# A change to a kernel

A Trainium2 kernel in raw Bass. Each change is traced through the code before it is run; then its result is given, and at the end why.

## The inputs

From the reference program:

~~~python
D_MODEL = 1024
BATCH = 1
SEQ = 256
DEPTH = 2
GRID_W = 64
CTX_LEN = 256
N_EVEN = (DEPTH + 1) // 2
N_ODD = DEPTH // 2
N_MOD = 6
NORM_EPS = 1e-6
ROPE_BASE = 10000.0
Q_BLOCK = 128
NEG_INF = -1e30
A_GROUPS = 4
A_GROUP_DIM = 128
A_WIDTH = A_GROUPS * A_GROUP_DIM
CHUNK = 128
B_HEADS = 4
B_HEAD_DIM = 64
B_WIDTH = B_HEADS * 2 * B_HEAD_DIM
EVEN_IN = 2 * A_WIDTH + 3 * B_WIDTH
C_HEADS = 8
C_HEAD_DIM = 64
C_WIDTH = C_HEADS * C_HEAD_DIM
WIN_H = 8
WIN_W = 16
D_HEADS = 4
D_NOPE = 64
D_ROPE = 32
D_VDIM = 128
Q_LORA = 256
KV_LORA = 128
D_WIDTH = D_HEADS * D_VDIM
ODD_IN = 3 * C_WIDTH + Q_LORA + KV_LORA + D_ROPE
MIX_WIDTH = A_WIDTH + B_WIDTH
D_FF = 2816
N_EXPERTS = 8
TOP_K = 2
D_FF_EXPERT = 3584
kernel_name = 'hybrid_diffusion_trunk'
~~~

The reference program's inputs, by name, type and shape:

~~~text
x: float32 [1, 256, 1024]
c: float32 [1, 1024]
ctx: float32 [1, 256, 1024]
c_ctx: float32 [1024]
w_mod: float32 [2, 1024, 6144]
b_mod: float32 [2, 6144]
norm_g: float32 [2, 4, 1024]
ev_w_in: float32 [1, 1024, 2560]
ev_w_out: float32 [1, 1024, 1024]
sgu_w: float32 [1, 4, 128, 128]
sgu_b: float32 [1, 4, 128]
sgu_g: float32 [1, 512]
diff_lq1: float32 [1, 64]
diff_lk1: float32 [1, 64]
diff_lq2: float32 [1, 64]
diff_lk2: float32 [1, 64]
diff_subln_g: float32 [1, 128]
ffn_w1: float32 [1, 1024, 2816]
ffn_w3: float32 [1, 1024, 2816]
ffn_w2: float32 [1, 2816, 1024]
od_w_in: float32 [1, 1024, 1952]
od_w_out: float32 [1, 1024, 1024]
na_rpb: float32 [1, 8, 15, 31]
mla_gq: float32 [1, 256]
mla_w_uq: float32 [1, 256, 384]
mla_gkv: float32 [1, 128]
mla_w_ukv: float32 [1, 128, 768]
router_w: float32 [1, 1024, 8]
moe_w1: float32 [1, 8, 1024, 3584]
moe_w3: float32 [1, 8, 1024, 3584]
moe_w2: float32 [1, 8, 3584, 1024]
~~~

## The kernel

This version passes the check below. Parts that the changes do not touch are left out, as marked.

~~~python
import math
import numpy as np
import concourse.bass as bass
from concourse import mybir
from contextlib import ExitStack
F32 = mybir.dt.float32
F32R = mybir.dt.float32r
I32 = mybir.dt.int32
U32 = mybir.dt.uint32
ALU = mybir.AluOpType
ACT = mybir.ActivationFunctionType
AX = mybir.AxisListType.X
P = 128
D = 1024
KT = D // P
CTX = 256
TOK = 512
SEQ = 256
# ... lines 19 to 29 left out
NE = 8
FFE = 3584
JE = FFE // 512
UNIT = 2048
NRAW = 6
NSPLIT = 2
NSP_E = 3
CAP = 128
# ... lines 38 to 78 left out
def weight_units(w):
# ... lines 80 to 83 left out
    units = mods(0, 1) + mods(4, 5)
    for s in range(10):
        units.append(("split", "ev", cols(w["ev_w_in"][0], 256 * s)))
# ... lines 87 to 89 left out
        if s == 2:
            units.append(("direct", "sgu", [(0, (4, P), w["sgu_w"][0].rearrange("g p q -> p g q"))]))
        if s >= 6:
            units += mods(2 * s - 4, 2 * s - 2)
    for s in range(4):
        units.append(("split", "evo", cols(w["ev_w_out"][0], 256 * s)))
# ... lines 96 to 103 left out
    units += [("split", "down", [(0, (2, D), down[:, 2 * s:2 * s + 2, :])]) for s in range(FT // 2)]
    units += mods(32, 36)
    od = w["od_w_in"][0]
    for s in OD_ORDER:
        units.append(("split", "od", cols(od, min(256 * s, OD_IN - 256))))
        if s == 1:
            units += mods(36, 40)
        if s == 2:
            units.append(("latent", "latent", [(0, (2, 384), w["mla_w_uq"][0].rearrange("(k p) n -> p k n", p=P)),
                                               (768, (768,), w["mla_w_ukv"][0])]))
# ... lines 114 to 120 stand in the diff
    order = [("a", 0), ("b", 0)]
    for j in range(1, JE):
        order += [("a", j), ("b", j), ("d", j - 1)]
    return order + [("d", JE - 1)]
ORDER = expert_order()
NU = 2 * len(ORDER)
NORM_USES = {"tmp": ("n1", "n2", "n3", "n4", "n5", "n6"), "h": ("n2", "n4", "n6"),
# ... lines 128 to 133 stand in the diff
    ctx = ExitStack()
    with ctx:
        def sb(name, shape, dt=F32):
            return ctx.enter_context(nc.sbuf_tensor(name, shape, dt))
        sems = {}
        def nsem(name, kind, v):
            return S("norm_" + kind), KT * NORM_USES[kind].index(name) + v
        def S(name):
            if name not in sems:
                sems[name] = ctx.enter_context(nc.semaphore(name))
            return sems[name]
        RAW = sb("raw_weights", [P, NRAW, UNIT])
        SPH = sb("split_high", [P, NSPLIT, UNIT], F32R)
        SPL = sb("split_low", [P, NSPLIT, UNIT], F32R)
        X = sb("residual", [P, KT, TOK])
# ... lines 149 to 162 stand in the diff
        BM = sb("b_mod_cols", [P, 96])
        VC = sb("vector_cols", [P, V_ALL])
        SC = sb("silu_c", [P, KT, 32])
        MROW = sb("mod_row_buffers", [P, 2, 512])
# ... lines 167 to 172 stand in the diff
        def ov(a, n, *shape):
            v = OV[:, a:a + n]
            if len(shape) == 2:
                return v.rearrange("p (a b) -> p a b", a=shape[0])
            return v
# ... lines 178 to 192 left out
        HFULL = Y[:, :, 256:512]
        YACC = [Y[:, 2 * i:2 * i + 2, 0:256] for i in range(4)]
        HTH = HH[:, 0:4, :].rearrange("p (t f) n -> p t (f n)", t=2)
        HTL = HL[:, 0:4, :].rearrange("p (t f) n -> p t (f n)", t=2)
        GROW, GE, SIL = [X[:, 2 * c:2 * c + 2, 0:256] for c in range(2)], X[:, 4:6, 0:256], X[:, 6:8, 0:256]
        GDIAG = X[:, 4:8, 0:256].rearrange("p a (b n) -> p a b n", b=2)
        RT = TAB[:, 0, :]
# ... lines 200 to 202 left out
        need, count = [], [0] * NRAW
        release, ns, nd = [], 0, 0
        split_at, direct_at, mod_at = [], [], []
        of = {}
# ... lines 207 to 231 left out
        def raw_of(r):
            return RAW[:, r % NRAW, :]
        def esplit(u):
            g = u % NSP_E
            if g < NSPLIT:
                return SPH[:, g, :], SPL[:, g, :]
            return (HH[:, 4:8, :].rearrange("p a b -> p (a b)"), HL[:, 4:8, :].rearrange("p a b -> p (a b)"))
# ... lines 239 to 262 left out
        N = {
            "n1": norm("n1", KT, ys(0), TOK, D, ("y_evac0", lambda t: t + 1)),
            "n2": norm("n2", KT, xs(0), TOK, D, ("norm_res", lambda t: nsem("n1", "res", t + 1)[1]), bank=4),
            "n3": norm("n3", KT, ys(0), TOK, D, ("ffn_evac", lambda t: t + 1), bank=0),
            "n4": norm("n4", KT, xs(0), TOK, D, ("norm_res", lambda t: nsem("n3", "res", t + 1)[1])),
            "n5": norm("n5", KT, ys(256), SEQ, D, ("y_evac1", lambda t: t + 1), bank=3),
            "n6": norm("n6", KT, xs(256), SEQ, D, ("norm_res", lambda t: nsem("n5", "res", t + 1)[1])),
# ... lines 270 to 317 left out
        def link(dve, ins):
            own_steps[0] += 1
            ins.then_inc(S("vector_step"), 1)
            dve.wait_ge(S("vector_step"), own_steps[0])
        def dve_rstd(dve, n):
            dve.wait_ge(*norm_root(n["name"]))
            dve.reciprocal(n["root"], n["root"]).then_inc(S("norm_recip"), 1)
# ... lines 325 to 345 left out
        def act_modulate(act, n, l, which, c0, full=False):
            a, sh = mod_vectors(l, which)
            nt, wd = n["nt"], n["width"]
            for t in range(nt):
# ... lines 350 to 357 left out
                if not full:
                    act.wait_ge(*nsem(n["name"], "h", t + 1))
                    act.activation(HH[:, t, c0:TOK], HF[:, t % 2, :wd], ACT.Copy).then_inc(S("norm_hh"), 1)
# ... lines 361 to 389 left out
        def act_split(act, s, j):
            r = split_at[s]
            if j == 0:
                act.wait_ge(S(f"raw{r % NRAW}"), need[r])
# ... lines 394 to 415 left out
        def unit_used(s):
            if s in of["down"]:
                d = of["down"].index(s)
                return S("gk_used"), 2 * d + (9 if d == FT // 2 - 1 else 2)
            return S("bank_full"), full_after[s]
# ... lines 421 to 458 left out
        def pe_mod_rows(pe, i, bank):
            r = mod_at[i]
            pe.wait_ge(S(f"raw{r % NRAW}"), need[r])
# ... lines 462 to 516 left out
        def act_mods(act, g0, g1, rows):
            for g in range(g0, g1):
# ... lines 519 to 521 left out
                act.activation(MROW[:, g % 2, :], PS[rows][:, :], ACT.Copy).then_inc(S("mod_rows"), 1)
        def dve_mods(dve, v0, v1, bank):
            l, m0, c0, n = v0 // 6, 8 * (v0 % 6), 16 * (v0 % 6), v1 - v0
            dve.wait_ge(S("mod_turned"), 2 * v1)
            dve.tensor_tensor(MOD[:, l, m0:m0 + 8 * n, :],
                              PS[bank][:, c0:c0 + 16 * n].rearrange("p (m v) -> p m v", v=2),
                              BM[:, 48 * l + m0:48 * l + m0 + 8 * n].rearrange("p (m o) -> p m o", o=1)
                              .to_broadcast([P, 8 * n, 2]), ALU.add).then_inc(S("mod_evac"), n)
            dve.wait_ge(S("mod_evac"), v1)
        def dve_first_pair(dve, g):
# ... lines 532 to 540 left out
            dve.scalar_tensor_tensor(VEC[:, 0, 0, 2 * g:2 * g + 2, :], MOD[:, 0, 8 + 2 * g:10 + 2 * g, :], 1.0, gain,
                                     ALU.add, ALU.mult).then_inc(S("first_affine"), 1)
        def act_first_tiles(act, g):
# ... lines 544 to 555 left out
            act.activation(HH[:, t, :], HF[:, 0, :], ACT.Copy).then_inc(S("norm_hh"), 1)
            act.wait_ge(S("first_odd"), g + 1)
            act.activation(HH[:, t + 1, :], HF[:, 1, :], ACT.Copy).then_inc(S("norm_hh"), 1)
# ... lines 559 to 606 left out
        def pe_attention(pe, a, units, between=lambda i: None):
# ... lines 608 to 640 left out
        def act_attention(act, a, units, between=lambda i: None):
            for i in range(len(units) + 3):
# ... lines 643 to 664 left out
                if i >= 4 and i % 2 == 0 and a == 1:
# ... lines 666 to 668 left out
                    act.activation(HH[dst], src, ACT.Copy).then_inc(S("o_high"), 1)
        def dve_attention(dve, a, units, between=lambda i: None):
            lag = 3 + a
            for i in range(len(units) + lag):
                between(i)
                if i < len(units):
# ... lines 675 to 681 left out
                    if u["bias"]:
                        dve.wait_ge(S("bias_ready"), i + 1)
                        local = PS[2 * (i % 2)][:, CTX:]
                        dve.tensor_tensor(local, local, BT[:, i % 2, :], ALU.add).then_inc(S("biased"), 1)
# ... lines 686 to 690 left out
                if 1 <= i <= len(units):
# ... lines 692 to 697 left out
                    if nm == 2:
                        link(dve, dve.tensor_scalar(PB[:, b + 1, :n], PB[:, b + 1, :n], SM[:, c + 5:c + 6],
                                                    SM[:, 1:2], ALU.mult, ALU.mult))
                        dve.scalar_tensor_tensor(PB[:, b, :n], PB[:, b, :n], SM[:, c + 4:c + 5], PB[:, b + 1, :n],
                                                 ALU.mult, ALU.add).then_inc(S(f"prob{a}"), 1)
# ... lines 703 to 722 left out
        def dve_sgu(dve, g):
# ... lines 724 to 733 left out
            dve.tensor_tensor(U[:, g, :], t1, U[:, g, :], ALU.mult).then_inc(S("sgu_out"), 1)
# ... lines 735 to 739 left out
        def pe_rope(pe, l, ready, tiles=range(8)):
            for i in tiles:
# ... lines 742 to 745 left out
                pe.matmul(PS[4 + i % 2][0:x.shape[0], :SEQ], r, x, start=True, stop=True).then_inc(S(f"rot{l}"), 1)
        def dve_rope(dve, l, tiles=range(8)):
            for i in tiles:
# ... lines 749 to 754 left out
                dve.tensor_tensor(t1, PS[4 + i % 2][0:n, :SEQ], s, ALU.mult).then_inc(S(f"rot_sin{l}"), 1)
                link(dve, dve.tensor_tensor(t2, x, c, ALU.mult))
                dve.wait_ge(S(f"rot_sin{l}"), i + 1)
                dve.tensor_tensor(x, t1, t2, ALU.add).then_inc(S(f"roped{l}"), 1)
# ... lines 759 to 763 left out
        def dve_key_rope(dve):
# ... lines 765 to 768 left out
            dve.tensor_tensor(KROT, t1, t2, ALU.add).then_inc(S("key_roped"), 1)
# ... lines 770 to 776 left out
        def _(sp):
# ... lines 778 to 782 left out
            sp.dma_start(OV[V_C:V_C + 8, P:2 * P], w["c_ctx"].rearrange("(m p) -> m p", p=P)).then_inc(S("rows_in"), 16)
# ... lines 784 to 787 left out
            sp.dma_start(OV[V_GKV:V_GKV + 1, P:2 * P], w["mla_gkv"]).then_inc(S("rows_in"), 16)
            sp.dma_start(OV[V_SUB:V_SUB + 1, P:2 * P], w["diff_subln_g"]).then_inc(S("rows_in"), 16)
# ... lines 790 to 794 left out
            def load(r):
                for off, shape, src in UNITS[r][2]:
# ... lines 797 to 800 left out
                    sp.dma_start(dst, src).then_inc(S(f"raw{r % NRAW}"), 16)
            def expert_load(b, e, u):
# ... lines 803 to 811 left out
                sp.dma_start(dst, src).then_inc(S(f"eraw{u % NRAW}"), 16)
            def experts(b):
                g0 = b * NE * NU
                for u in range(NRAW):
                    if b == 0:
                        sem, v = release[len(UNITS) - NRAW + (u - len(UNITS)) % NRAW]
                        sp.wait_ge(S(sem), v)
                    else:
                        sp.wait_ge(S("e_low"), g0 - NRAW + u + 1)
# ... lines 821 to 826 left out
                for u in range(NU - NRAW):
                    sp.wait_ge(S("e_low"), g0 + (NE - 1) * NU + u + 1)
                    expert_load(b, NE - 1, u + NRAW)
# ... lines 830 to 841 left out
            for r in range(len(UNITS)):
                if r == split_at[of["odo"][2]]:
                    load_bias()
                if r >= NRAW:
                    sem, v = release[r - NRAW]
# ... lines 847 to 849 left out
            sp.wait_ge(S("flag_ready"), 1)
            more = sp.value_load(SM[0:1, 60:61].bitcast(I32))
# ... lines 852 to 859 left out
        def _(pool):
            for i, k in enumerate(("diff_lq1", "diff_lk1", "diff_lq2", "diff_lk2")):
                pool.dma_start(OV[:, 256 + 64 * i:320 + 64 * i], bass.AP(w[k].tensor, 0, [[0, P], [1, 64]]))\
                    .then_inc(S("lambda_in"), 16)
# ... lines 864 to 869 stand in the diff
                mask = CON[:, C_MASK:C_MASK + GRID].rearrange("p (o n) -> p o n", o=1).to_broadcast([P, 4, GRID])
                neg = CON[:, C_NEG:C_NEG + GRID].rearrange("p (o n) -> p o n", o=1).to_broadcast([P, 4, GRID])
                pool.tensor_tensor(b, b, mask, ALU.mult).then_inc(S("masked"), 1)
                pool.wait_ge(S("masked"), i + 1)
                pool.tensor_tensor(b, b, neg, ALU.add).then_inc(S("bias_ready"), 1)
        @block.scalar
        def _(act):
            act.wait_ge(S("consts_in"), 16)
            act.activation(IDR[:, :], ident, ACT.Copy).then_inc(S("ident_r"), 1)
# ... lines 879 to 884 left out
            act.activation(SM[:, 4:6], SM[:, 2:4], ACT.Exp).then_inc(S("lam_exp"), 1)
            act.wait_ge(S("eps"), 1)
            act_table(act, ACT.Sqrt, 47)
            for t in range(TT):
                act.wait_ge(S(f"tokens_in{t // 2}"), 16)
                act.activation(SQUARED0[t], TOKENS[t], ACT.Square, accum_out=SM[:, 8 + t:9 + t])\
                   .then_inc(S("token_sums"), 1)
            act.wait_ge(S("token_sums"), TT)
            act.activation(SM[:, 12:16], SM[:, 8:12], ACT.Sqrt, bias=SM[:, 0:1], scale=1.0 / D)\
               .then_inc(S("token_root"), 1)
            for f in range(1, KT, 2):
                act.wait_ge(S("x_full"), f + 1)
                act.activation(X[:, f, :], PS[f % 4][:, :], ACT.Copy).then_inc(S("x_odd"), 1)
# ... lines 898 to 901 left out
            for g, s in run("ev"):
# ... lines 903 to 922 left out
                if s == 4:
                    act.wait_ge(S("sgu_var"), 1)
                    act.activation(SM[:, 36:40], SM[:, 28:32], ACT.Sqrt, bias=SM[:, 0:1]).then_inc(S("sgu_std"), 1)
            act.wait_ge(*unit_used(of["ev"][-1]))
            for g in range(4):
                act.wait_ge(S("sgu_out"), g + 1)
                act.activation(HH[:, g, :], U[:, g, :], ACT.Copy).then_inc(S("sgu_high"), 1)
# ... lines 930 to 938 left out
            for h in range(4):
                act_mods(act, 8 + h, 9 + h, 5)
                act.wait_ge(S("sub_out"), h + 1)
                act.activation(HH[:, 4 + h, :], OUN[:, h, :], ACT.Copy).then_inc(S("sub_high"), 1)
            for g, s in run("evo"):
                to(g + 1)
                for j in range(2):
                    act.wait_ge(*bank_full(g, j))
                    act.activation(Y[:, 2 * s + j, :], PS[j][:, :], ACT.Copy).then_inc(S("y_evac0"), 1)
# ... lines 948 to 966 left out
            for k in range(FT):
                act.wait_ge(S("g_done"), k + 1)
                if k == 0:
                    act.wait_ge(*unit_used(of["up"][-1]))
                if k >= 4:
                    act.wait_ge(S("gk_used"), k - 3)
                act.activation(HH[:, k % 4, :], G[:, k, :], ACT.Copy).then_inc(S("gk_high"), 1)
# ... lines 974 to 977 left out
            def act_latent(i0, i1):
                for i in range(i0, i1):
                    act.wait_ge(S("mla_full"), i + 1)
                    b = PS[2 + i % 2]
                    if i < 4:
                        act.activation(QD[0:96, i, :], b[0:96, :SEQ], ACT.Copy, scale=SCALE_D).then_inc(S("mla_evac"), 1)
                    elif i < 8:
                        act.activation(KD[0:64, i - 4, :], b[0:64, :], ACT.Copy).then_inc(S("mla_evac"), 1)
                    else:
                        act.activation(VD[:, i - 8, :], b[:, :], ACT.Copy).then_inc(S("mla_evac"), 1)
            for g, p, s in run_od():
# ... lines 989 to 998 left out
                for j in range(2):
# ... lines 1000 to 1004 left out
                    elif s < 4:
                        act.activation(KC[:, 2 * (s - 2) + j, :], b[:, :], ACT.Copy).then_inc(S("od_evac"), 1)
                    elif s < 6:
                        dst = VCT[:, 2 * j:2 * j + 2, 256 * (s - 4):256 * (s - 3)]
                        act.activation(dst, b[:, :].rearrange("p (t n) -> p t n", t=2), ACT.Copy)\
                           .then_inc(S("od_evac"), 1)
                    elif s == 6:
                        act.activation(CQ[:, j, :], b[:, :SEQ], ACT.Copy).then_inc(S("od_evac"), 1)
                    elif j == 0:
                        act.activation(CKV, b[:, :], ACT.Copy).then_inc(S("od_evac"), 1)
                    else:
                        act.activation(KD[64:96, 0, :], b[96:128, :], ACT.Copy).then_inc(S("od_evac"), 1)
                    to(min(g + 2, of["od"][-1]), j)
# ... lines 1018 to 1021 left out
            act.wait_ge(*unit_used(of["odo"][0] - 1))
# ... lines 1023 to 1027 left out
            for g, s in run("odo"):
                to(g + 1)
                for j in range(2):
                    act.wait_ge(*bank_full(g, j))
                    act.activation(Y[:, 2 * s + j, 256:512], PS[j][:, :SEQ], ACT.Copy).then_inc(S("y_evac1"), 1)
                    to(g + 2, j)
                for j in range(2):
                    act_square(act, N["n5"], 2 * s + j)
            act_root(act, N["n5"])
            act_mods(act, 22, 24, 5)
# ... lines 1038 to 1058 stand in the diff
                def xe_high(e, r):
                    act.wait_ge(S("xe_full"), 2 * (NE * b + e) + r + 1)
                    act.activation(XEH[:, 2 * r:2 * r + 2, :, :],
                                   PS[XBANK[r]][:, :].rearrange("p (f e n) -> p f e n", f=2, e=2),
                                   ACT.Copy).then_inc(S("xe_high"), 1)
                def gt_high(e, j):
                    act.wait_ge(S("gt_full"), e * JE + (JE * NE * b + j + 1))
                    act.activation(GTH[:, j % 2, :], PS[6][:, :], ACT.Copy).then_inc(S("gt_high"), 1)
                def ye_high(e):
                    for c in range(2):
# ... lines 1069 to 1072 left out
                        act.activation(YEH[:, 512 * c:512 * c + 512], PS[4 + c][:, :], ACT.Copy)\
                           .then_inc(S("ye_high"), 1)
                def onehot_turned():
                    for i in range(4):
                        act.wait_ge(S("pt_full"), 4 * b + i + 1)
                        act.activation(MPT[:, 2 * i:2 * i + 2, :], PS[CBANK[i]][:, :].rearrange("p (e n) -> p e n", e=2),
# ... lines 1079 to 1084 stand in the diff
                            if b == 0 and e == 0 and u < 2:
                                continue
                            act.wait_ge(S(f"eraw{u % NRAW}"), e * (16 * NU // NRAW)
                                        + (16 * (NE * NU // NRAW) * b + 16 * (u // NRAW + 1)))
                            act.wait_ge(S("e_slots"), e * NU + (g0 + u + 1))
                            act.activation(esplit(u)[0], RAW[:, u % NRAW, :], ACT.Copy).then_inc(S("e_high"), 1)
                            if u == NU - 2 and not last_of_pair(e):
                                gt_high(e, JE - 1)
                        if i == 0:
                            if e >= 1:
                                ye_high(e - 1)
# ... lines 1096 to 1099 left out
                        if kind == "a":
# ... lines 1101 to 1104 left out
                            if j >= 1:
                                gt_high(e, j - 1)
                        if kind == "d" and j == JE - 2 and last_of_pair(e):
                            xe_high(e + 1, 0)
                            xe_high(e + 1, 1)
                            gt_high(e, JE - 1)
                            xe_high(e + 1, 2)
                            xe_high(e + 1, 3)
                ye_high(NE - 1)
# ... lines 1114 to 1132 left out
        def _(dve):
            link(dve, dve.memset(SM[:, :], 0.0))
            dve.memset(SM[:, 0:1], EPS).then_inc(S("eps"), 1)
# ... lines 1136 to 1153 left out
            def even_tile(f):
                dve.wait_ge(S("x_full"), f + 1)
                dve.tensor_copy(X[:, f, :], PS[f % 4][:, :]).then_inc(S("x_even"), 1)
            def scaled_tile(t):
                dve.wait_ge(S("x_odd" if t % 2 else "x_even"), t // 2 + 1)
                dve.tensor_tensor(XN[t], X[:, t, :], PS[6][:, :], ALU.mult).then_inc(S("first_scaled"), 1)
# ... lines 1160 to 1177 left out
            dve.tensor_scalar(SM[:, 45:46], SM[:, 0:1], 1.0, None, ALU.mult).then_inc(S("mod_evac"), 2)
            for g, s in run("ev"):
                to(g + 1)
                if s == 3:
                    dve.wait_ge(S("direct_used"), 1)
# ... lines 1183 to 1208 left out
            dve.wait_ge(*unit_used(of["ev"][-1]))
# ... lines 1210 to 1215 left out
            for b in range(2):
                dve.wait_ge(*norm_root(f"sub{b}"))
                dve.reciprocal(N[f"sub{b}"]["root"], N[f"sub{b}"]["root"]).then_inc(S("norm_recip"), 1)
            for h in range(5):
                if h < 4:
                    b = h // 2
                    dve.wait_ge(S("norm_spread"), N[f"sub{b}"]["index"] + 1)
                    dve.scalar_tensor_tensor(OUN[:, h, :], OUN[:, h, :], SM[:, 24:25], N[f"sub{b}"]["rs"][h % 2],
                                             ALU.mult, ALU.mult).then_inc(S("sub_out"), 1)
# ... lines 1225 to 1240 left out
            for g, s in run("up"):
                to(g + 1)
                if s % 2 == 1:
                    p = s // 2
                    for j in range(2):
                        dve.wait_ge(*bank_full(g, j))
                        dve.wait_ge(S("silu_done"), 2 * p + j + 1)
                        dve.tensor_tensor(G[:, 2 * p + j, :], PS[(4 * p + 2 + j) % 6][:, :],
                                          Y[:, 2 * (p % 2) + j, :], ALU.mult).then_inc(S("g_done"), 1)
# ... lines 1250 to 1299 left out
            for k in range(KT):
                last = dve.tensor_scalar(GDIAG[:, k // 2, k % 2, :], ident, VEC[:, 1, 3, k, 1:2], None, ALU.mult)
            last.then_inc(S("grow_diag"), 1)
            def low_of(u):
                hi, lo = esplit(u)
                dve.tensor_tensor(lo, RAW[:, u % NRAW, :], hi.bitcast(F32), ALU.subtract).then_inc(S("e_low"), 1)
            dve.wait_ge(S("e_high"), 1)
# ... lines 1307 to 1309 left out
            IF = RT[:, 48:64].rearrange("p (t e) -> p t e", t=2)
            EXP, DIF, G1, G2 = RT[:, 64:66], RT[:, 66:68], RT[:, 68:70], RT[:, 70:72]
            SEL = RT[:, 80:96].rearrange("p (t e) -> p t e", t=2)
            GATE = RT[:, 96:112].rearrange("p (t e) -> p t e", t=2)
# ... lines 1314 to 1320 stand in the diff
            for t in range(2):
                last = dve.max(MX[:, t, :], LG[:, t, :])
            link(dve, last)
            for t in range(2):
                last = dve.max_index(IX[:, t, :], MX[:, t, :], LG[:, t, :])
            link(dve, last)
            dve.tensor_tensor(DIF, MX[:, :, 1], MX[:, :, 0], ALU.subtract).then_inc(S("top_diff"), 1)
            link(dve, dve.tensor_copy(IF, IX))
            iota8 = CON[:, C_IOTA:C_IOTA + NE]
            for t in range(2):
                dve.tensor_scalar(T1[:, t, :], iota8, IF[:, t, 0:1], None, ALU.is_equal)
                last = dve.tensor_scalar(T2[:, t, :], iota8, IF[:, t, 1:2], None, ALU.is_equal)
            link(dve, last)
            dve.tensor_tensor(SEL, T1, T2, ALU.add).then_inc(S("selected"), 1)
            for i in range(4):
                f, t = i // 2, i % 2
                dve.wait_ge(S("htok_high"), i + 1)
# ... lines 1338 to 1361 stand in the diff
                    dve.tensor_scalar(POS, POS, -float(CAP), None, ALU.add).then_inc(S("later_slots"), 1)
                    dve.wait_ge(S("later_slots"), 1)
                def xe_low(e, r):
                    dve.wait_ge(S("xe_high"), 2 * (NE * b + e) + r + 1)
                    dve.tensor_tensor(XEL[:, 2 * r:2 * r + 2, :, :],
                                      PS[XBANK[r]][:, :].rearrange("p (f e n) -> p f e n", f=2, e=2),
                                      XEH[:, 2 * r:2 * r + 2, :, :].bitcast(F32), ALU.subtract)\
                       .then_inc(S("xe_low"), 1)
                def onehot(e):
                    for t in range(2):
                        last = dve.tensor_scalar(MP[:, t, e, :], CON[:, C_IOTA:C_IOTA + P], POS[:, t, e:e + 1], None,
# ... lines 1373 to 1376 left out
                if b == 0:
                    dve.wait_ge(S("e_high"), 2)
                    low_of(1)
                for r in range(4):
                    xe_low(0, r)
# ... lines 1382 to 1387 stand in the diff
                        ysl = slice(512 * c, 512 * c + 512)
                        dve.tensor_tensor(YEL[:, ysl], PS[4 + c][:, :], YEH[:, ysl].bitcast(F32), ALU.subtract)\
                           .then_inc(S("ye_low"), 1)
                def gather(e):
                    for r in range(4):
# ... lines 1393 to 1395 left out
                        if b == 0 and e == 0:
                            dve.tensor_scalar(acc, part, GATE[:, t, e:e + 1], None, ALU.mult)\
                               .then_inc(S("comb_done"), 1)
                        else:
                            dve.scalar_tensor_tensor(acc, part, GATE[:, t, e:e + 1], acc, ALU.mult, ALU.add)\
                               .then_inc(S("comb_done"), 1)
                def gt_low(e, j):
                    dve.wait_ge(S("gt_high"), e * JE + (JE * NE * b + j + 1))
                    dve.tensor_tensor(GTL[:, j % 2, :], PS[6][:, :], GTH[:, j % 2, :].bitcast(F32), ALU.subtract)\
                       .then_inc(S("gt_low"), 1)
                for e in range(NE):
                    for i, (kind, j) in enumerate(ORDER):
                        for u in (2 * i, 2 * i + 1):
                            if b == 0 and e == 0 and u < 2:
                                continue
                            dve.wait_ge(S("e_high"), e * NU + (g0 + u + 1))
                            low_of(u)
                            if u == NU - 2 and not last_of_pair(e):
                                gt_low(e, JE - 1)
                        if i == 0:
                            if e >= 1:
                                ye_low(e - 1)
# ... lines 1418 to 1423 left out
                        if kind == "b":
# ... lines 1425 to 1428 left out
                            dve.tensor_tensor(GE, PS[2 * (j % 2) + 1][:, :].rearrange("p (a n) -> p a n", a=2), SIL,
                                              ALU.mult).then_inc(S("ge_free"), 1)
# ... lines 1431 to 1439 left out
            def finish(b):
# ... lines 1441 to 1446 left out
                dve.tensor_tensor(SM[:, 16:18], SM[:, 12:14], SM[:, 14:16], ALU.add).then_inc(S("out_sums"), 1)
# ... lines 1448 to 1450 left out
                for i in range(4):
                    dve.wait_ge(S("out_full"), i + 1)
                    dve.scalar_tensor_tensor(OUTT[:, i, :], OUTT[:, i, :], SM[:, 20 + i // 2:21 + i // 2],
                                             PS[(0, 1, 4, 5)[i]][:, :], ALU.mult, ALU.add).then_inc(S("out_ready"), 1)
# ... lines 1455 to 1464 left out
        def _(pe):
            pe.wait_ge(S("consts_in"), 16)
            pe.wait_ge(S("rows_in"), 8 * 16)
            pe.transpose(PS[0][:, 0:96], OV[0:96, 0:P], CON[0:96, C_ID:C_ID + 96]).then_inc(S("cols_full"), 1)
# ... lines 1469 to 1511 left out
            for g, s in run("ev"):
# ... lines 1513 to 1527 left out
                if s == 3:
                    r = direct_at[0]
                    pe.wait_ge(S(f"raw{r % NRAW}"), need[r])
# ... lines 1531 to 1533 left out
                    last.then_inc(S("direct_used"), 1)
# ... lines 1535 to 1592 left out
            def pe_latent(i0, i1):
                for i in range(i0, i1):
                    if i == 0:
                        pe.wait_ge(S(f"raw{r % NRAW}"), need[r])
# ... lines 1597 to 1649 left out
            for g, s in run("odo"):
# ... lines 1651 to 1655 left out
                pe_sum_pair(pe, N["n5"], s - 1)
            pe_sum_pair(pe, N["n5"], 3)
            pe_mod_rows(pe, 44, 5)
            pe_mod_rows(pe, 45, 5)
            pe_spread(pe, N["n5"])
# ... lines 1661 to 1686 stand in the diff
            pe.matmul(PS[5][:, 8:16], tri, SEL[:, 1, :], start=True, stop=False)
# ... lines 1688 to 1693 stand in the diff
            def experts(b):
                g0 = b * NE * NU
                def turn_onehots():
                    for i in range(4):
                        for e in range(2):
                            for t in range(2):
                                last = pe.matmul(PS[CBANK[i]][:, 256 * e + P * t:256 * e + P * t + P],
                                                 MP[:, t, 2 * i + e, :], IDR[:, :], start=True, stop=True)
                        last.then_inc(S("pt_full"), 1)
                def dispatch(e, r):
                    for f in range(2):
                        n = 0
                        for t in range(2):
                            for half in (HTH, HTL):
                                k = P * (2 * r + f)
                                last = pe.matmul(PS[XBANK[r]][:, 256 * f:256 * f + 256], half[:, t, k:k + P],
                                                 MP[:, t, e:e + 2, :], start=(n == 0), stop=(n == 3))
                                n += 1
# ... lines 1712 to 1718 stand in the diff
                def up(e, i, xkind, j):
                    bank = PS[2 * (j % 2) + (xkind == "b")]
                    for q in range(2):
                        u = 2 * i + q
                        pe.wait_ge(S("e_low"), e * NU + (g0 + u + 1))
                        if i == 0 and e % 2 == 0:
                            pe.wait_ge(S("xe_low"), 2 * (NE * b + e) + 2 * q + 2)
                        hi, lo = esplit(u)
                        for k in range(4):
                            a = slice(512 * k, 512 * k + 512)
                            kk = 4 * q + k
                            last = three(pe, bank[:, :], XEH[:, kk, e % 2, :], XEL[:, kk, e % 2, :], hi[:, a], lo[:, a],
# ... lines 1731 to 1734 left out
                def turn(e, j):
                    pe.wait_ge(S("ge_free"), e * JE + (JE * NE * b + j + 2))
                    if j >= 1:
                        pe.wait_ge(S("gt_low"), e * JE + (JE * NE * b + j))
# ... lines 1739 to 1743 left out
                def down(e, i, j, between=None):
                    pe.wait_ge(S("gt_low"), e * JE + (JE * NE * b + j + 1))
                    for q in range(2):
                        u = 2 * i + q
                        pe.wait_ge(S("e_low"), e * NU + (g0 + u + 1))
                        hi, lo = esplit(u)
                        by_half = e == NE - 1 and j == JE - 1 and q == 1
                        for k, c in ((0, 0), (1, 0), (0, 1), (1, 1)) if by_half else ((0, 0), (0, 1), (1, 0), (1, 1)):
                            kk = 2 * q + k
                            gs = slice(P * kk, P * kk + P)
                            a = slice(D * k + 512 * c, D * k + 512 * c + 512)
                            last = three(pe, PS[4 + c][:, :], GTH[:, j % 2, gs], GTL[:, j % 2, gs], hi[:, a],
# ... lines 1756 to 1763 left out
                def combine(e):
                    for r in range(4):
                        t, c = r % 2, r // 2
                        pe.wait_ge(S("ye_low"), 2 * (NE * b + e) + c + 1)
                        turned, y = MPT[:, e, P * t:P * t + P], slice(512 * c, 512 * c + 512)
                        pe.matmul(PS[CBANK[r]][:, :], turned, YEH[:, y], start=True, stop=False)
                        pe.matmul(PS[CBANK[r]][:, :], turned, YEL[:, y], start=False, stop=True)\
                          .then_inc(S("comb_full"), 1)
                for e in range(NE):
                    for i, (kind, j) in enumerate(ORDER):
                        if kind == "a":
                            if j >= 2:
# ... lines 1776 to 1781 stand in the diff
                            if j == 0 and e == 0:
                                pe.wait_ge(S("onehot"), b + 1)
                                turn_onehots()
                            elif j == 0:
                                combine(e - 1)
                            if j >= 1:
                                turn(e, j - 1)
                        elif kind == "b":
                            up(e, i, "b", j).then_inc(S("e_slots"), 1)
# ... lines 1791 to 1804 left out
            def finish():
                for i in range(4):
                    for k in range(4):
                        src = X[:, 4 * (i % 2) + k, CTX + P * (i // 2):CTX + P * (i // 2) + P]
                        last = pe.transpose(PS[(0, 1, 4, 5)[i]][:, P * k:P * k + P], src, ident)
                    last.then_inc(S("out_full"), 1)
            more = pe.value_load(SM[0:1, 60:61].bitcast(I32))
# ... lines 1812 to 1816 left out
_INS = ["x", "c", "ctx", "c_ctx", "w_mod", "b_mod", "norm_g", "ev_w_in", "ev_w_out", "sgu_w", "sgu_b", "sgu_g",
        "diff_lq1", "diff_lk1", "diff_lq2", "diff_lk2", "diff_subln_g", "ffn_w1", "ffn_w3", "ffn_w2",
        "od_w_in", "od_w_out", "mla_gq", "mla_w_uq", "mla_gkv", "mla_w_ukv", "router_w",
# ... lines 1820 to 1835 left out
~~~

## The check

Each version is built for the chip and then run in the instruction-level simulator with its race detector on. The run must end, and the outputs must be finite and agree with the reference within bounds. A version can fail by a data race, a semaphore race, a deadlock, NaN or inf, wrong values, a read of memory that it has not written, or a refusal by the build. The simulator fills memory that was never written with NaN and refuses most reads of bytes that still belong to an earlier tile. The race detector takes semaphore waits and drains, with what follows from them, as order. Queue order serves between TensorE's matmuls and transposes, except in the row-tile case below; on another engine it does not order a compute instruction's write after an earlier compute instruction's read, whatever the distance. It also counts as data races, when nothing orders them, two engines on one PSUM bank and 32-partition quadrant, reads included; two matmuls from different row tiles of one tiling mode into one bank and quadrant; and two Pool instructions in which different Q7 cores both read or both write the same 16 partitions, the cores being counted from each operand's start partition. A wait on an engine's compute instruction covers its earlier compute instructions. Most reads of SBUF or PSUM bytes last written under another tensor's name are refused, padding included.

## Change 1, to the kernel above

~~~diff
--- before.py
+++ after.py
@@ -114,7 +114,6 @@
     units += mods(40, 44)
     units += [("split", "odo", cols(w["od_w_out"][0], 256 * s)) for s in range(4)]
     units += mods(44, 48)
-    units.append(("direct", "router", [(0, (KT, NE), w["router_w"][0].rearrange("(k p) n -> p k n", p=P))]))
     return units
 NORMS = ["sub0", "sub1", "n1", "n2", "n3", "n4", "cq", "ckv", "n5", "n6"]
 def expert_order():
@@ -128,6 +127,7 @@
              "hh": ("n0", "n2", "n4"), "hl": ("n0", "n2", "n4"), "res": ("n1", "n3", "n5")}
 XBANK = (7, 2, 3, 1)
 CBANK = (6, 7, 2, 3)
+GBANK = (6, 4)
 TBANK = (4, 7)
 OBANK = (5, 6)
 def trunk(nc, w, out):
@@ -149,14 +149,6 @@
         HH = sb("h_high", [P, KT, TOK], F32R)
         HL = sb("h_low", [P, KT, TOK], F32R)
         Y = sb("y", [P, KT, TOK])
-        OVS = ExitStack()
-        OV = OVS.enter_context(nc.sbuf_tensor("overlay", [P, 12288], F32))
-        OVS.close()
-        XEH, XEL = sb("xe_high", [P, KT, 2, CAP], F32R), sb("xe_low", [P, KT, 2, CAP], F32R)
-        GTH, GTL = sb("gt_high", [P, 2, 512], F32R), sb("gt_low", [P, 2, 512], F32R)
-        MP = sb("expert_onehot", [P, 2, NE, CAP], F32R)
-        MPT = sb("expert_onehot_t", [P, NE, SEQ], F32R)
-        YEH, YEL = sb("ye_high", [P, D], F32R), sb("ye_low", [P, D], F32R)
         CON = sb("constants", [P, C_ALL])
         TAB = sb("angles", [P, 4, SEQ])
         IDR = sb("ident_r", [P, P], F32R)
@@ -167,6 +159,15 @@
         MOD = sb("modulation", [P, 2, 48, 2])
         VEC = sb("affine", [P, 2, 4, KT, 2])
         SM = sb("small", [P, 64])
+        RW = sb("router_weights", [P, KT, NE])
+        OVS = ExitStack()
+        OV = OVS.enter_context(nc.sbuf_tensor("overlay", [P, 12288], F32))
+        OVS.close()
+        MP = sb("expert_onehot", [P, 2, NE, CAP], F32R)
+        MPT = sb("expert_onehot_t", [P, NE, SEQ], F32R)
+        XEH, XEL = sb("xe_high", [P, KT, 2, CAP], F32R), sb("xe_low", [P, KT, 2, CAP], F32R)
+        GTH, GTL = sb("gt_high", [P, 2, 512], F32R), sb("gt_low", [P, 2, 512], F32R)
+        YEH, YEL = sb("ye_high", [P, D], F32R), sb("ye_low", [P, D], F32R)
         PS = [ctx.enter_context(nc.psum_tensor(f"bank{i}", [P, 512], F32)) for i in range(8)]
         ident, ones = CON[:, C_ID:C_ID + P], CON[:, C_ONE:C_ONE + P]
         tri = CON[:, C_TRI:C_TRI + P]
@@ -864,6 +865,7 @@
             pool.wait_ge(*nsem("n0", "hl", KT))
             pool.dma_start(TAB[:, :, :].rearrange("p a b -> p (a b)"), w["angles"]).then_inc(S("angles_in"), 16)
             pool.dma_start(SBB, bass.AP(w["sgu_b"].tensor, 0, [[0, P], [1, 512]])).then_inc(S("sgu_b_in"), 16)
+            pool.dma_start(RW[:, :, :], w["router_w"][0].rearrange("(k p) n -> p k n", p=P)).then_inc(S("router_in"), 16)
             for i in range(NB_):
                 pool.wait_ge(S(f"toeplitz{i % 2}"), 32 * (i // 2 + 1))
                 b = BT[:, i % 2, :].rearrange("p (k n) -> p k n", k=4)
@@ -1038,21 +1040,17 @@
             act_squares(act, N["n6"])
             act_root(act, N["n6"])
             act_modulate(act, N["n6"], 1, 1, 256, full=True)
+            act.wait_ge(*unit_used(of["odo"][-1]))
+            for f in range(2):
+                act.wait_ge(S(f"eraw{f}"), 16)
+                act.activation(esplit(f)[0], RAW[:, f, :], ACT.Copy).then_inc(S("e_high"), 1)
+                act.wait_ge(S("htok_full"), f + 1)
+                for t in range(2):
+                    act.activation(HTH[:, t, 512 * f:512 * f + 512], PS[2 * t + f][:, :], ACT.Copy)\
+                       .then_inc(S("htok_high"), 1)
             act_table(act, ACT.Exp, 51)
-            act.wait_ge(*unit_used(of["odo"][-1]))
-            for u in range(2):
-                act.wait_ge(S(f"eraw{u}"), 16)
-                act.activation(esplit(u)[0], RAW[:, u, :], ACT.Copy).then_inc(S("e_high"), 1)
-            for i in range(4):
-                f, t = i // 2, i % 2
-                act.wait_ge(S("htok_full"), f + 1)
-                act.activation(HTH[:, t, 512 * f:512 * f + 512], PS[2 * t + f][:, :], ACT.Copy).then_inc(S("htok_high"), 1)
             act.wait_ge(S("top_diff"), 1)
             act.activation(RT[:, 64:66], RT[:, 66:68], ACT.Exp).then_inc(S("top_exp"), 1)
-            for c in range(2):
-                act.wait_ge(S("grow_full"), c + 1)
-                act.activation(GROW[c], PS[6 + c][:, :].rearrange("p (a n) -> p a n", a=2), ACT.Copy)\
-                   .then_inc(S("grow"), 1)
             act_table(act, ACT.Silu, 52)
             def experts(b):
                 g0 = b * NE * NU
@@ -1079,6 +1077,11 @@
                                        ACT.Copy).then_inc(S("mpt_done"), 1)
                 for r in range(4):
                     xe_high(0, r)
+                if b == 0:
+                    for c in range(2):
+                        act.wait_ge(S("grow_full"), c + 1)
+                        act.activation(GROW[c], PS[GBANK[c]][:, :].rearrange("p (a n) -> p a n", a=2), ACT.Copy)\
+                           .then_inc(S("grow"), 1)
                 for e in range(NE):
                     for i, (kind, j) in enumerate(ORDER):
                         for u in (2 * i, 2 * i + 1):
@@ -1314,7 +1317,7 @@
             T1 = RT[:, 112:128].rearrange("p (t e) -> p t e", t=2)
             T2 = RT[:, 128:144].rearrange("p (t e) -> p t e", t=2)
             POS = RT[:, 144:160].rearrange("p (t e) -> p t e", t=2)
-            dve.wait_ge(S("direct_used"), len(direct_at))
+            dve.wait_ge(S("logits"), 1)
             for t in range(2):
                 last = dve.tensor_copy(LG[:, t, :], PS[4 + t][:, 0:8])
             link(dve, last)
@@ -1338,24 +1341,11 @@
                 dve.tensor_tensor(HTL[:, t, 512 * f:512 * f + 512], PS[2 * t + f][:, :],
                                   HTH[:, t, 512 * f:512 * f + 512].bitcast(F32), ALU.subtract)\
                    .then_inc(S("htok_low"), 1)
-            dve.wait_ge(S("top_exp"), 1)
-            link(dve, dve.tensor_scalar(G1, EXP, 1.0, None, ALU.add))
-            link(dve, dve.reciprocal(G1, G1))
-            link(dve, dve.tensor_tensor(G2, G1, EXP, ALU.mult))
-            for t in range(2):
-                last = dve.tensor_scalar(T1[:, t, :], T1[:, t, :], G1[:, t:t + 1], None, ALU.mult)
-            link(dve, last)
-            for t in range(2):
-                last = dve.scalar_tensor_tensor(GATE[:, t, :], T2[:, t, :], G2[:, t:t + 1], T1[:, t, :],
-                                                ALU.mult, ALU.add)
-            link(dve, last)
             dve.wait_ge(S("positions"), 1)
             link(dve, dve.scalar_tensor_tensor(POS, PS[5][:, 0:16].rearrange("p (t e) -> p t e", t=2), 1.0, SEL,
                                           ALU.add, ALU.mult))
             link(dve, dve.tensor_scalar(POS, POS, -1.0, None, ALU.add))
             link(dve, dve.tensor_reduce(SM[:, 56:57], PS[5][:, 16:24], AX, ALU.max))
-            link(dve, dve.tensor_scalar(SM[:, 57:58], SM[:, 56:57], float(CAP), None, ALU.is_gt))
-            dve.tensor_copy(SM[:, 60:61].bitcast(I32), SM[:, 57:58]).then_inc(S("flag_ready"), 1)
             def experts(b):
                 g0 = b * NE * NU
                 if b:
@@ -1382,6 +1372,20 @@
                 for e in range(2, NE):
                     last = onehot(e)
                 last.then_inc(S("onehot"), 1)
+                if b == 0:
+                    dve.wait_ge(S("top_exp"), 1)
+                    link(dve, dve.tensor_scalar(G1, EXP, 1.0, None, ALU.add))
+                    link(dve, dve.reciprocal(G1, G1))
+                    link(dve, dve.tensor_tensor(G2, G1, EXP, ALU.mult))
+                    for t in range(2):
+                        last = dve.tensor_scalar(T1[:, t, :], T1[:, t, :], G1[:, t:t + 1], None, ALU.mult)
+                    link(dve, last)
+                    for t in range(2):
+                        last = dve.scalar_tensor_tensor(GATE[:, t, :], T2[:, t, :], G2[:, t:t + 1], T1[:, t, :],
+                                                        ALU.mult, ALU.add)
+                    link(dve, last)
+                    link(dve, dve.tensor_scalar(SM[:, 57:58], SM[:, 56:57], float(CAP), None, ALU.is_gt))
+                    dve.tensor_copy(SM[:, 60:61].bitcast(I32), SM[:, 57:58]).then_inc(S("flag_ready"), 1)
                 def ye_low(e):
                     for c in range(2):
                         dve.wait_ge(S("ye_high"), 2 * (NE * b + e) + c + 1)
@@ -1661,26 +1665,25 @@
             pe_mods(pe, 46, 48, 5, 7, turned=22)
             pe_sums(pe, N["n6"])
             pe_spread(pe, N["n6"])
-            r = direct_at[-1]
-            pe.wait_ge(S(f"raw{r % NRAW}"), need[r])
-            rw = raw_of(r)[:, 0:64].rearrange("p (k n) -> p k n", k=KT)
+            pe.wait_ge(S("router_in"), 16)
             pe.wait_ge(S("y_evac1"), 8)
             for k in range(KT):
                 pe.wait_ge(*nsem("n6", "h", k + 1))
                 for t in range(2):
-                    last = pe.matmul(PS[4 + t][:, 0:8], HFULL[:, k, P * t:P * t + P], rw[:, k, :],
+                    last = pe.matmul(PS[4 + t][:, 0:8], HFULL[:, k, P * t:P * t + P], RW[:, k, :],
                                      start=(k == 0), stop=(k == KT - 1))
                 if k == KT - 1:
-                    last.then_inc(S("direct_used"), 1)
+                    last.then_inc(S("logits"), 1)
                 for t in range(2):
                     last = pe.transpose(PS[2 * t + k // 4][:, P * (k % 4):P * (k % 4) + P],
                                         HFULL[:, k, P * t:P * t + P], ident)
                 if k % 4 == 3:
                     last.then_inc(S("htok_full"), 1)
+            def gain_rows(c):
+                pe.matmul(PS[GBANK[c]][:, :], ones, X[:, 4 + 2 * c:6 + 2 * c, 0:256], start=True, stop=True)\
+                  .then_inc(S("grow_full"), 1)
             pe.wait_ge(S("grow_diag"), 1)
-            for c in range(2):
-                pe.matmul(PS[6 + c][:, :], ones, X[:, 4 + 2 * c:6 + 2 * c, 0:256], start=True, stop=True)\
-                  .then_inc(S("grow_full"), 1)
+            gain_rows(0)
             pe.wait_ge(S("selected"), 1)
             SEL = RT[:, 80:96].rearrange("p (t e) -> p t e", t=2)
             pe.matmul(PS[5][:, 0:8], tri, SEL[:, 0, :], start=True, stop=True)
@@ -1688,6 +1691,7 @@
             pe.matmul(PS[5][:, 8:16], ones, SEL[:, 0, :], start=False, stop=True)
             pe.matmul(PS[5][:, 16:24], ones, SEL[:, 0, :], start=True, stop=False)
             pe.matmul(PS[5][:, 16:24], ones, SEL[:, 1, :], start=False, stop=True).then_inc(S("positions"), 1)
+            gain_rows(1)
             pe.wait_ge(S("htok_low"), 4)
             pe.sem_inc(S("e_slots"), NSP_E)
             pe.wait_ge(S("ident_r"), 1)
@@ -1712,7 +1716,6 @@
                     last.then_inc(S("xe_full"), 1)
                 if b:
                     pe.wait_ge(S("comb_done"), 4 * NE * b)
-                pe.wait_ge(S("grow"), 2)
                 pe.wait_ge(S("onehot_first"), b + 1)
                 for r in range(4):
                     dispatch(0, r)
@@ -1776,6 +1779,7 @@
                                 pe.wait_ge(S("ge_free"), e * JE + (JE * NE * b + j))
                             if j == 1 and e == 0:
                                 pe.wait_ge(S("mpt_done"), 4 * b + 4)
+                                pe.wait_ge(S("grow"), 2)
                             elif j == 1:
                                 pe.wait_ge(S("comb_done"), 4 * (NE * b + e))
                             up(e, i, "a", j).then_inc(S("e_slots"), 1)
~~~

### Trace

1. Hunks, in order.
- The `("direct", "router", ...)` unit goes, so UNITS is one shorter.
- `GBANK = (6, 4)` is added.
- `XEH, XEL, GTH, GTL, MP, MPT, YEH, YEL` are reordered over the closed `overlay`, which moves with them, and `RW` [128, 8, 8] is new.
- Pool gains a DMA into RW, incrementing `router_in`.
- ACT interleaves the first two expert splits with `htok_high`, puts the Exp table after them, and drops the GROW copies there.
- ACT gets the GROW copies back inside `experts(0)`, after four `xe_high`, reading PS[6] and PS[4].
- DVE waits on `logits` instead of `direct_used`. Its gate arithmetic and flag move after the `onehot` increment.
- PE waits on `router_in` and uses RW. `gain_rows(0)` writes PS[6], and `gain_rows(1)` writes PS[4] after `positions`.
- PE loses `pe.wait_ge(S("grow"), 2)` before the dispatches and gains it at `j == 1 and e == 0`.

2. Overlay sizes in floats per partition. MP is 2*8*128 = 2048, MPT 8*256 = 2048, XEH and XEL 2*2048, GTH and GTL 2*1024, YEH and YEL 2*1024. The sum is 12288, exactly the width of `overlay`. The tensors still end where it ends. RW adds 64 floats, 256 bytes. The widths of CON and VC are not shown, so the full total cannot be formed; growth is small.

3. Could MP, now first in the overlay, be written over live OV bytes? DVE writes MP after `htok_high` 4 and `positions` 1. The first follows ACT's n6 modulation and earlier ACT work. The second is a PE increment behind the odo matmuls. Pool's bias work was consumed by attention long before. MPT is written by ACT after `pt_full`, XEH by ACT after `xe_full`, and XEL by DVE after `xe_high`. Each is written under its own name before its read. The visible waits cover the new placement.

4. Who writes RW? `pool.dma_start(RW[:, :, :], ...)` with an increment of 16, and PE executes `pe.wait_ge(S("router_in"), 16)`. It is the only printed DMA on that semaphore. The DMA page takes the full 16 as landed. RW[:, k, :] is [128, 8], the same shape and dtype as the old view. No fault here.

5. Does removing a raw unit break the ring handover? `release[len(UNITS) - NRAW + (u - len(UNITS)) % NRAW]` picks, for each u in 0..5, the last unit whose index is u modulo 6, for any length. The removed unit was the last, so `direct_at[0]` remains sgu. The release construction is left out, and nothing printed depends on a fixed count.

6. Can ACT's new order block? ACT: `eraw0`, `e_high` 1, `htok_full` 1, two copies (`htok_high` 2), `eraw1`, `e_high` 2, `htok_full` 2, two copies (`htok_high` 4). `eraw` comes from SP, `htok_full` from PE, whose loop needs only `nsem("n6","h",...)`, `y_evac1` and the router. DVE waits for `e_high` 1, then `logits`, then emits `top_diff`, then takes `htok_high` 1..4. ACT's Exp waits for `top_diff` 1, which precedes DVE's `htok_high` waits. No cycle forms. The copy into `esplit(0)` and HTH follows `unit_used(of["odo"][-1])`, so the old split and HH readers are finished.

7. Late gate arithmetic: DVE waits for `top_exp` after `onehot` is incremented. ACT emits `top_exp` before `experts(0)`. T1, T2 and EXP lie in separate RT columns 112:144 and 64:66, and POS in 144:160 does not touch them. GATE is first used in gather, later on the same engine and behind a `link`. SM[:, 56:57] is read before `later_slots` work. This closes.

8. PS[4] in `gain_rows(1)`: earlier contents are the logits, read by DVE into LG. DVE then emits `selected`, after linked steps, and PE waits for `selected` 1 before the matmul. The next PE write of PS[4] is `down`, through PS[4 + c]. ORDER is a0, b0, a1, b1, d0, and a1 has `pe.wait_ge(S("grow"), 2)` in front. So bank 4 is held until ACT has read it.

9. PS[7] is now used by `dispatch(0, 0)` through XBANK[0]. GROW no longer reads it. Banks 2, 3 and 1 carried htok transposes, and `htok_low` 4 covers both their readers. The dispatches are sound without the grow wait.

10. PS[6] in `gain_rows(0)`: which PE write follows? In the first a unit (e = 0, i = 0, j = 0) the `j == 1` tests are false, so the grow wait is not met. PE runs `up(0, 0, "a", 0)`, writing PS[0], then
`pe.wait_ge(S("onehot"), b + 1)` and `turn_onehots()`.
With i = 0 the latter writes `PS[CBANK[0]]`, and `CBANK = (6, 7, 2, 3)`, so PS[6]: four matmuls covering columns 0:512, the whole bank.

11. Is ACT's read of PS[6] finished by then? ACT's order is `xe_high(0, 0)` to `xe_high(0, 3)`, then `act.wait_ge(S("grow_full"), 1)` and the GROW[0] copy from `PS[GBANK[0]]` = PS[6]. PE's waits on the way, besides `selected` 1 and `ident_r` 1, which stand before the dispatches, are:
- `htok_low` 4 and `onehot_first` 1, both before any `xe_high`;
- `e_low` 1 and 2, fed by `e_high` 1 and 2, emitted well before;
- `xe_low` 2 and 4, fed by `xe_high` up to 4, ACT's instruction immediately before the GROW copy;
- `onehot` 1, emitted by DVE after the four `xe_low` and the `onehot(e)` for e = 2..7.
None of these needs the GROW copy. A wait covering `xe_high` 4 covers ACT's earlier instructions only, and the copy is a later one.

12. Might DVE carry the order? DVE's `top_exp` wait comes after the `onehot` increment and concerns an earlier ACT instruction anyway. The left-out lines in DVE's onehot part stand before `low_of(1)`, therefore before the `xe_low` chain; a wait there for `grow` would stop DVE before `xe_low` 1. The left-out tail of `up` lies after its matmul call and within the function shared by all j. A wait there is not shown, and the diff, which places `grow` itself at j == 1, adds none.

13. Before the change the grow wait stood ahead of all dispatches, so this pair was ordered. Now at j = 1 the wait comes one a unit and one b unit too late for bank 6. ACT may be reading the gain row while PE overwrites the bank with turned one-hots. The PSUM page treats a TensorE write with a ScalarE read on one bank and quadrant as a collision, and the access also overlaps in bytes.

14. Timing may well let the copy finish first, since `up` has two groups of weights to stream and DVE has twelve one-hot instructions. That affects values only. The detector needs a wait, and none exists. The b = 1 pass has no GROW copy, so the fault occurs in the first expert only.

15. Weighing: RW, the overlay order, bank 4 and the late gates hold. The unordered ACT read of PS[6] against `turn_onehots` is present on every schedule as a missing edge, and is met before any wrong GROW value could reach an output. The forecast is a data race on PSUM bank 6.

Verdict before the run: it fails with a data race (chance of passing: 5 in 100).

### Result

The version failed with a data race.

~~~text
PsumBankConflict: PSUM bank conflict (core 0): PE WRITE(bank6) and the earlier Activation READ(bank6) both use PSUM bank 6, partitions 0-31, and nothing orders them: the earlier instruction is Activation instruction #538 and engine PE is only synchronized with Activation instructions through #537.
Prior Instruction I-3031 : ACT Activation wait:S[grow_full]>=1 out=[dt.float32@residual_set:[[4096, 128], [512, 2], [1, 256]]] in=[dt.float32@bank6_set:[[512, 128], [1, 512]], 0, 1, 0] func=ActivationFunctionType.Copy  update:S[grow]++1
Current Instruction I-14414 :  PE Matmult wait:S[onehot]>=1 out=[dt.float32@bank6_set:[[512, 128], [1, 128]]] in=[dt.float32r@ident_r_set:[[128, 128], [1, 128]], dt.float32r@expert_onehot_set:[[2048, 128], [1, 128]]] start_tensor_calc=True stop_tensor_calc=True tile_size=(128, 128) tile_position=(0, 0) 
~~~

## Trying a fix

Steps 10 and 11 found it: Activation #538 (I-3031) is the GROW[0] copy from bank 6; PE is synchronized only through #537, the last xe_high(0, 3). I-14414 is turn_onehots' first matmul, behind onehot alone. The repair waits there for grow 1; bank 4 keeps grow 2.

~~~diff
--- before.py
+++ after.py
@@ -1786,4 +1786,5 @@
                             if j == 0 and e == 0:
                                 pe.wait_ge(S("onehot"), b + 1)
+                                pe.wait_ge(S("grow"), 1)
                                 turn_onehots()
                             elif j == 0:
~~~

The first grow increment belongs to the bank 6 copy, so PE now overwrites the bank after that read. The copy needs only the four xe_high and grow_full, all fed by earlier PE work, so no cycle forms. In the b = 1 pass the count is already met. Bank 4 stays held by grow 2 before the first down. The remaining risk is a second fault in the left-out lines, such as an overlay alias or a wait that leaned on the old order. Chance of passing: 85 in 100.

The patched version passed the check.

The run confirms that the added wait closes the reported pair and that no second fault showed; the patched version was not run on a chip. It cures the fault with the order the overwrite needs and no more: grow 1 covers the bank 6 copy, and grow 2 still guards bank 4. It gives up only the overlap of `turn_onehots()` with that copy; the dispatches and the first a unit still run ahead of both waits.

## Why change 1 failed

The deciding rule is the check's, and the Trainium skill's PSUM page gives it too: two engines on one bank and quadrant need an order, reads included. Before the change, `pe.wait_ge(S("grow"), 2)` stood ahead of the dispatches, and so ahead of every later write to the gain-row banks.

On a chip nothing orders the pair either: an overlap would raise `PSUM_COLLISION` or spoil the gain row. Whether timing ever brings them together is not run.

The trace in hindsight. The forecast was right, by the real cause. Steps 10 and 11 decided it. Step 13 is false in "one a unit and one b unit too late for bank 6": `up(0, 0, "a", 0)` stands before `turn_onehots()`, so only the b unit at j = 0 lies between the overwrite and the a unit that carries the wait. Step 12 rested partly on left-out lines of `up` and DVE; the message settles that they hold no ordering wait. Steps 3 and 5 also lean on unprinted lines; the patched version passes with both arrangements. The trace named no second fault, and the run showed none.

To carry over. When a PSUM read is moved later and its wait is moved with it, list every later access to that bank by another engine, using the index tables, here `GBANK[0]` against `CBANK[0]`. Check that each one sharing a quadrant with the read is ordered after it, by this wait or by another that covers the read. An order for the write to the other bank alone is not enough.
